# A change to a kernel

A Trainium2 kernel in Tile. Each change is traced through the code before it is run; then its result is given, and at the end why.

## The inputs

From the reference program:

~~~python
D_MODEL = 1024
BATCH = 1
SEQ = 1024
DEPTH = 1
DEC_BATCH = 1
DEC_SEQ = 64
PAST_LEN = 128
CHUNK = 64
RET_HEADS = 8
RET_DK = 64
RET_DV = 64
RET_QK = RET_HEADS * RET_DK
RET_WIDTH = RET_HEADS * RET_DV
RET_THETA = 10000.0
DIFF_HEADS = 4
DIFF_DK = 64
DIFF_DV = 2 * DIFF_DK
DIFF_QK = DIFF_HEADS * 2 * DIFF_DK
DIFF_WIDTH = DIFF_HEADS * DIFF_DV
ROPE_THETA = 500000.0
ROPE_DIM = DIFF_DK // 4
MIX_WIDTH = RET_WIDTH + DIFF_WIDTH
Q_BLOCK = 128
EPS = 1e-6
NEG_BIG = -1e30
IN_SIZES = (RET_QK, RET_QK, RET_WIDTH, RET_WIDTH, DIFF_QK, DIFF_QK, DIFF_WIDTH, DIFF_WIDTH)
IN_SPLITS = tuple(sum(IN_SIZES[:i + 1]) for i in range(len(IN_SIZES) - 1))
IN_WIDTH = sum(IN_SIZES)
kernel_name = 'hybrid_retention_diffattn_stream_step'
_first_inputs = setup_inputs
_narrow_inputs = setup_inputs
_drawn_inputs = setup_inputs
def setup_inputs(seed: int = 0) -> dict:
    key = jax.random.key(seed)
    ks = jax.random.split(key, 15)
    f32 = jnp.float32
    nrm = jax.random.normal
    return {
        'x_prompt': nrm(ks[0], (BATCH, SEQ, D_MODEL), f32),
        'x_sample': nrm(ks[1], (DEC_BATCH, DEC_SEQ, D_MODEL), f32),
        'cache_k': nrm(ks[2], (DEPTH, DEC_BATCH, PAST_LEN, DIFF_HEADS, DIFF_DV), f32),
        'cache_v': nrm(ks[3], (DEPTH, DEC_BATCH, PAST_LEN, DIFF_HEADS, DIFF_DV), f32),
        'state_ret': nrm(ks[4], (DEPTH, DEC_BATCH, RET_HEADS, RET_DK, RET_DV), f32),
        'norm_g': 1.0 + 0.02 * nrm(ks[5], (DEPTH, D_MODEL), f32),
        'w_in': nrm(ks[6], (DEPTH, D_MODEL, IN_WIDTH), f32) * (D_MODEL ** -0.5),
        'w_out': nrm(ks[7], (DEPTH, MIX_WIDTH, D_MODEL), f32) * (MIX_WIDTH ** -0.5),
        'ret_norm_g': 1.0 + 0.02 * nrm(ks[8], (DEPTH, RET_WIDTH), f32),
        'diff_norm_g': 1.0 + 0.02 * nrm(ks[9], (DEPTH, DIFF_DV), f32),
        'lam_q1': 0.1 * nrm(ks[10], (DEPTH, DIFF_DK), f32),
        'lam_k1': 0.1 * nrm(ks[11], (DEPTH, DIFF_DK), f32),
        'lam_q2': 0.1 * nrm(ks[12], (DEPTH, DIFF_DK), f32),
        'lam_k2': 0.1 * nrm(ks[13], (DEPTH, DIFF_DK), f32),
        'final_norm_g': 1.0 + 0.02 * nrm(ks[14], (D_MODEL,), f32),
    }
def setup_inputs(seed=0):
    import zlib
    import numpy as np
    out = dict(_first_inputs(seed))
    spreads = {}
    factors = {}
    for name, (base, spread) in spreads.items():
        noise = np.random.default_rng([zlib.crc32(name.encode()), seed]).standard_normal(out[name].shape)
        drawn = base * np.exp(spread * noise) if base else spread * noise
        out[name] = __import__('jax').numpy.asarray(drawn.astype(out[name].dtype))
    for name, factor in factors.items():
        out[name] = (out[name] * factor).astype(out[name].dtype)
    return out
def setup_inputs(seed=0):
    out = dict(_narrow_inputs(seed))
    wider = {'ret_norm_g': 8.85, 'diff_norm_g': 9.56, 'lam_q1': 12.0, 'final_norm_g': 3.23}
    for name, times in wider.items():
        mean = out[name].mean()
        out[name] = (mean + times * (out[name] - mean)).astype(out[name].dtype)
    return out
def setup_inputs(seed=0):
    import zlib
    import numpy as np
    out = dict(_drawn_inputs(seed))
    spreads = {}
    factors = {}
    for name, (base, spread) in spreads.items():
        noise = np.random.default_rng([zlib.crc32(name.encode()), seed]).standard_normal(out[name].shape)
        drawn = base * np.exp(spread * noise) if base else spread * noise
        out[name] = __import__('jax').numpy.asarray(drawn.astype(out[name].dtype))
    for name, factor in factors.items():
        out[name] = (out[name] * factor).astype(out[name].dtype)
    return out
~~~

## The kernel

This version passes the check below. Parts that the changes do not touch are left out, as marked.

~~~python
import math
from contextlib import ExitStack
import numpy as np
import concourse.bass as bass
import concourse.tile as tile
from concourse import mybir
from concourse.masks import make_identity
from concourse._compat import with_exitstack
F32 = mybir.dt.float32
F32R = mybir.dt.float32r
AF = mybir.ActivationFunctionType
ALU = mybir.AluOpType
AX = mybir.AxisListType
PSUM = bass.MemoryType.PSUM
DRAM = bass.MemoryType.DRAM
D = 1024
SEQ = 1024
NS = 64
PAST = 128
NT = SEQ // 128
KD = D // 128
EPS = 1e-6
NEG_BIG = -1e30
LAMBDA_INIT = 0.8 - 0.6 * math.exp(-0.3 * 0)
RET_H = 8
DIFF_H = 4
WRING = 12
D_QK, D_SPLIT, D_SC, D_SOFT, D_SOFT2, D_WT, D_WT2, D_NORM = 3000, 2600, 1600, 4500, 6000, 1600, 1000, 5000
R_QK, R_T, R_AT, R_NORM = 5500, 1300, 2600, 3500
MIXA = 4
X8 = 4000
# ... lines 32 to 39 stand in the diff
    nc = tc.nc
    pe, act, dve, pool = nc.tensor, nc.scalar, nc.vector, nc.gpsimd
    ctx.enter_context(tc.manual_schedule(engines={mybir.EngineType.PE}))
    class clk:
        t = 0.0
    def mm(out, lhsT, rhs, start, stop):
        n = 1
        for d in rhs.shape[1:]:
            n *= d
        clk.t += max(n, 256) / 2.37 if rhs.dtype == F32R else max(4 * n / 2.35, 214)
        pe.matmul(out, lhsT, rhs, start=start, stop=stop)
    def tr(out, in_):
        n = in_.shape[0]
        clk.t += 109
        pe.transpose(out, in_, ident[:n, :n])
    cp = ctx.enter_context(tc.tile_pool(name="cp", bufs=1))
    xp = ctx.enter_context(tc.tile_pool(name="xp", bufs=1))
    wp = ctx.enter_context(tc.tile_pool(name="wp", bufs=1))
    sp = ctx.enter_context(tc.tile_pool(name="sp", bufs=2))
    ps = ctx.enter_context(tc.tile_pool(name="ps", bufs=2, space=PSUM))
    dp = ctx.enter_context(tc.tile_pool(name="dp", bufs=1, space=DRAM))
    raw_w = {}
    def load_w(g, kk, parts=1):
        r = wp.tile([128, 2, 512], F32, tag="wraw", name=f"wr{g}_{kk}", bufs=WRAW)
        src = I["wg"][g, :, 2 * kk:2 * kk + 2] if g < 8 else I["wo"][g - 8, :, 2 * kk:2 * kk + 2]
        for p in range(parts):
            sl = slice(2 * p // parts, 2 * (p + 1) // parts)
            nc.sync.dma_start(r[:, sl], src[:, sl])
        raw_w[g, kk] = r
    wsp = {}
    def split_w_hi(g, k):
        s = wp.tile([128, 2, 512], F32R, tag="wsp", name=f"ws{g}_{k}", bufs=WRING)
        act.activation(s[:, 0, :], raw_w[g, k // 2][:, k % 2, :], AF.Copy)
        wsp[g, k] = s
    def split_w_lo(g, k, eng):
        s = wsp[g, k]
        eng.tensor_tensor(s[:, 1, :], raw_w[g, k // 2][:, k % 2, :], s[:, 0, :].bitcast(F32), ALU.subtract)
# ... lines 77 to 83 stand in the diff
    m05 = cp.tile([128, 9], F32, name="m05")
    pool.memset(m05, -0.5)
    early = cp.tile([128, 424], F32, name="early")
    nc.scalar.dma_start(early, I["early"])
    ng = early[:, 0:8]
    dcs = early[:, 8:296].rearrange("p (t a d) -> p t a d", t=9, a=2)
    dgn = early[:, 296:424]
    wz = sp.tile([128, 256], mybir.dt.bfloat16, tag="mx", name="wz", bufs=2)
    pool.memset(wz, 0.0)
    wps = ps.tile([128, 512], F32, tag="o", name="wps", bufs=6 - M_BUFS)
    def warm(n):
        for _ in range(n):
            pe.matmul(wps[:, 0:256], wz[:, 0:128], wz, start=True, stop=True)
    warm(WARM)
    def rsq(out, ss, inv_n, n, rows):
        dve.tensor_scalar(out, ss, inv_n, EPS, ALU.mult, ALU.add)
        pool.tensor_tensor(out, out, m05[:rows, :n], ALU.pow)
# ... lines 101 to 159 stand in the diff
    ls = cp.tile([128, 2], F32, name="ls")
    nlam = cp.tile([128, 1], F32, name="nlam")
    lv = lamv.rearrange("p (a b) d -> p a b d", a=2)
    pool.tensor_tensor(lp, lv[:, :, 0, :], lv[:, :, 1, :], ALU.mult)
    dve.tensor_reduce(ls, lp, AX.X, ALU.add)
    act.activation(ls, ls, AF.Exp)
    pool.tensor_tensor(nlam, ls[:, 1:2], ls[:, 0:1], ALU.subtract)
    pool.tensor_scalar(nlam, nlam, -LAMBDA_INIT, None, ALU.add)
    qpads, vpads = [], []
    for b in range(2):
        t = cp.tile([128, 2, 128], F32, name=f"qpad{b}")
        pool.memset(t, 0.0)
        qpads.append(t)
        t = cp.tile([128, 256], F32, name=f"vpad{b}")
        pool.memset(t, 0.0)
        vpads.append(t)
    S = [cp.tile([128, 128], F32, name=f"S{b}") for b in range(2)]
    mixd = dp.tile([7, 128, SEQ + NS], F32, name="mixd")
    state = {}
    done = set()
# ... lines 180 to 195 stand in the diff
                        load_w(g + 1, 2 + k // 2)
                    if k < 4:
                        split_w(g + 1, k + 4)
            if k < KD - 1:
                yield
        for i in tiles:
            z = zz[i]
            if i == 8:
                z = xp.tile([NS, 512], F32, tag="xraw", name=f"zs{g}", bufs=2)
                act.activation(z, zz[i][64:128, :], AF.Copy)
                dve.tensor_tensor(z, z, zz[i][0:64, :], ALU.add)
            state[g, i] = z
    def gate_of(z, i, rows, gn, name):
        th = sp.tile([128, 128], F32, tag="th", name=f"th{name}", bufs=1)
        gt = sp.tile([128, 128], F32, tag="gt", name=f"gt{name}", bufs=3)
        act.activation(th[:rows], z[:rows, 384:512], AF.Tanh, scale=rstdh[:rows, i:i + 1])
        dve.scalar_tensor_tensor(gt[:rows], z[:rows, 384:512], rstdh[:rows, i:i + 1], gn[:rows], ALU.mult, ALU.mult)
        dve.scalar_tensor_tensor(gt[:rows], th[:rows], 1.0, gt[:rows], ALU.add, ALU.mult)
        return gt
    mixbuf = {}
    kbuf, vbuf = {}, {}
    KHH, KLL = {}, {}
    def mix_out(g, i, mx, rows):
        tp = ps.tile([128, 512], F32, tag="m", name=f"mt{g}_{i}", bufs=M_BUFS)
        tr(tp[:, :rows], mx[:rows])
        c, off = i // 2, 128 * (i % 2)
        if off == 0:
            mixbuf[g, c] = sp.tile([128, 256], F32, tag="mixT", name=f"mix{g}_{c}", bufs=5)
        with tc.high_priority(HM):
            act.activation(mixbuf[g, c][:, off:off + rows], tp[:, :rows], AF.Copy)
        done.add((g, i))
        if g < 7 and (i == 8 or i % 2 == 1):
            nc.sync.dma_start(mixd[g][:, 256 * c:256 * c + off + rows], mixbuf[g, c][:, :off + rows])
    def diff_post(g, h, i):
        z = state.pop((g, i))
        rows = 128 if i < 8 else NS
        r = rstd[:rows, i:i + 1]
        nm = f"{g}_{i}"
        if i == 0:
            vbuf[h] = sp.tile([128, NT, 128], F32, tag="vb", name=f"v{h}", bufs=1)
            KHH[h] = sp.tile([128, 2, SEQ], F32R, tag="khh", name=f"khh{h}", bufs=1)
            KLL[h] = sp.tile([128, 2, SEQ], F32R, tag="kll", name=f"kll{h}", bufs=1)
        if i % 4 == 0:
            kbuf[h] = sp.tile([128, 4, 128], F32, tag="kb", name=f"kb{nm}", bufs=1)
        if i < 8:
            kd, vd = kbuf[h][:, i % 4], vbuf[h][:, i]
        else:
            vs = sp.tile([NS, 128], F32, tag="vs", name=f"vs{h}", bufs=1)
# ... lines 244 to 266 stand in the diff
            nc.sync.dma_start(O["v"][h], vbuf[h])
        if i == 8:
# ... lines 269 to 293 stand in the diff
        segs = [blocks[b:b + per] for b in range(0, len(blocks), per)]
        ns = len(segs)
        P = []
        zz = sp.tile([128, 2, 2], F32, tag="zz", name=f"zz{nm}", bufs=2)
        nm_ = sp.tile([128, 2, 2], F32, tag="nm", name=f"nm{nm}", bufs=2)
        for c in range(2):
            p = sp.tile([128, 1024], F32, tag="p", name=f"p{nm}_{c}", bufs=PB)
            P.append(p)
            scs = []
            for n, bl in enumerate(segs):
                a, b = bl[0][0], bl[-1][0] + bl[-1][1]
                sc = ps.tile([128, 512], F32, tag="m", name=f"s{nm}_{c}_{n}", bufs=M_BUFS)
                scs.append((a, b, sc))
                mm(sc[:rows, 0:b - a], qs[:, c, :], khh[:, c, a:b], start=True, stop=False)
                mm(sc[:rows, 0:b - a], qs[:, c, :], kll[:, c, a:b], start=False, stop=True)
                if i < 8 and n == ns - 1:
                    dve.memset(sc[0:64, b - a - 64:b - a], NEG_BIG)
                dve.tensor_reduce(nm_[:rows, n, c:c + 1], sc[:rows, 0:b - a], AX.X, ALU.max, negate=True)
# ... lines 312 to 314 left out
            for n, (a, b, sc) in enumerate(scs):
                act.activation(p[:rows, a:b], sc[:rows, 0:b - a], AF.Exp, bias=mx_, accum_out=zz[:rows, n, c:c + 1])
            if c == 1:
                rel("qs")
            else:
                yield D_SC, {}
        rz = sp.tile([128, 3], F32, tag="rz", name=f"rz{nm}", bufs=3)
        if ns == 2:
            dve.tensor_tensor(zz[:rows, 0], zz[:rows, 0], zz[:rows, 1], ALU.add)
        dve.reciprocal(rz[:rows, 0:2], zz[:rows, 0])
        dve.scalar_tensor_tensor(rz[:rows, 2:3], zz[:rows, 0, 0:1], nlam[:rows], rz[:rows, 1:2], ALU.mult, ALU.mult)
        wt = P[0]
        for b0, bl in enumerate(segs):
            a, b = bl[0][0], bl[-1][0] + bl[-1][1]
            dve.scalar_tensor_tensor(wt[:rows, a:b], P[1][:rows, a:b], rz[:rows, 2:3], P[0][:rows, a:b], ALU.mult, ALU.add)
        rel("p")
        yield D_SOFT if ns == 1 else D_SOFT2, dict(wT=1)
        j = 0
        for b0, bl in enumerate(segs):
            if b0 > 0:
                yield D_WT2, dict(wT=1)
            tp = ps.tile([128, 4, 128], F32, tag="m", name=f"wt{nm}_{b0}", bufs=M_BUFS)
            wT = sp.tile([128, 4, 128], F32, tag="wT", name=f"wT{nm}_{b0}", bufs=2)
            for n, (a, w_) in enumerate(bl):
                tr(tp[:w_, n, :rows], wt[:rows, a:a + w_])
            if b0 == ns - 1:
                rel("p")
            with tc.high_priority(HP):
                if i < 8:
                    nb = len(bl)
                    if b0 == 0:
                        dve.tensor_copy(wT[:, :nb], tp[:, :nb])
                    else:
                        act.activation(wT[:, :nb], tp[:, :nb], AF.Copy)
                else:
                    for n, (a, w_) in enumerate(bl):
                        dve.tensor_copy(wT[:w_, n, :rows], tp[:w_, n, :rows])
            yield D_WT, dict(o=1) if b0 == 0 else {}
            if b0 == 0:
                o = ps.tile([128, 512], F32, tag="o", name=f"o{nm}", bufs=(6 - M_BUFS))
            for n, (a, w_) in enumerate(bl):
                if i < 8:
                    vj = vbuf[h][:, j, :]
                else:
                    vj = cv if j == 0 else vs
                mm(o[:rows, 0:128], wT[:w_, n, :rows], vj, start=(j == 0), stop=(j == len(blocks) - 1))
                j += 1
            rel("wT")
        ss = sp.tile([128, 2], F32, tag="ss", name=f"ss{nm}", bufs=2)
        junk = sp.tile([128, 128], F32, tag="junk", name=f"junk{nm}", bufs=1)
        act.activation(junk[:rows], o[:rows, 0:128], AF.Square, scale=rz[:rows, 0:1], accum_out=ss[:rows, 0:1])
        rsq(ss[:rows, 0:1], ss[:rows, 0:1], 1.0 / 128, 1, rows)
        pool.tensor_tensor(ss[:rows, 1:2], ss[:rows, 0:1], rz[:rows, 0:1], ALU.mult)
        mx = sp.tile([128, 128], F32, tag="mx", name=f"mx{nm}", bufs=2)
        dve.scalar_tensor_tensor(mx[:rows], o[:rows, 0:128], ss[:rows, 1:2], gt[:rows], ALU.mult, ALU.mult)
        rel("gt")
        rel("o")
        yield D_NORM, {}
        mix_out(g, i, mx, rows)
    def ret_post(g, p, i):
        z = state.pop((g, i))
        rows = 128 if i < 8 else NS
        r = rstd[:rows, i:i + 1]
        nm = f"{g}_{i}"
        Sp = S[i // 8]
        if i == 8:
            nc.sync.dma_start(Sp, I["st"][p])
        qk = sp.tile([128, 4, 64], F32, tag="rqk", name=f"rqk{nm}", bufs=2)
        q = qk[:rows]
        dve.scalar_tensor_tensor(q, z[:rows, 0:256].rearrange("p (c d) -> p c d", c=4), r,
                                 dec[:rows, p].unsqueeze(2).to_broadcast([rows, 4, 64]), ALU.mult, ALU.mult)
        vp = vpads[i % 2][:rows]
        v2 = vp.rearrange("p (a b) -> p a b", b=64)[:, 0::3, :]
        act.activation(v2, z[:rows, 256:384].rearrange("p (a b) -> p a b", a=2), AF.Copy, scale=r)
        gt = gate_of(z, i, rows, rgn[:, 128 * p:128 * p + 128], nm)
        ta = sp.tile([128, 2, 4, 64], F32, tag="rta", name=f"rta{nm}", bufs=1)
        C = rcs[:rows, i, 0].unsqueeze(1).to_broadcast([rows, 8, 32])
        pool.tensor_tensor(ta[:rows, 0].rearrange("p a (b d) -> p (a b) d", b=2), q.rearrange("p a (b d) -> p (a b) d", b=2),
                           C, ALU.mult)
        for half in range(2):
            dve.tensor_tensor(ta[:rows, 1, :, 32 * half:32 * half + 32], q[:, :, 32 - 32 * half:64 - 32 * half],
                              rcs[:rows, i, 1 + half].unsqueeze(1).to_broadcast([rows, 4, 32]), ALU.mult)
        dve.tensor_tensor(q, ta[:rows, 0], ta[:rows, 1], ALU.add)
        yield R_QK + (X8 if i == 8 else 0), {}
        T = ps.tile([128, 2, rows], F32, tag="m", name=f"T{nm}", bufs=M_BUFS)
        for c in range(2):
            tr(T[:, c, :], qk[:rows, 2 * c:2 * c + 2].rearrange("p a b -> p (a b)"))
        qT = sp.tile([128, 128], F32, tag="rqT", name=f"rqT{nm}", bufs=2)
        kT = sp.tile([128, 128], F32, tag="rkT", name=f"rkT{nm}", bufs=2)
        qp = qpads[i % 2]
        act.activation(kT[:, :rows], T[:, 1], AF.Copy)
        act.activation(qT[:, :rows], T[:, 0], AF.Copy)
        for hh in range(2):
            act.activation(qp[64 * hh:64 * hh + 64, hh, :rows], T[64 * hh:64 * hh + 64, 0], AF.Copy)
        yield R_T, {}
        sc = ps.tile([128, 512], F32, tag="m", name=f"s{nm}", bufs=M_BUFS)
        s2 = sc[:, :2 * rows].rearrange("p (a b) -> p a b", a=2)
        mm(s2[:rows], kT[:, :rows], qp[:, :, :rows], start=True, stop=True)
        U = sc[:, 256:384]
        mm(U, qk[:rows, 2:4].rearrange("p a b -> p (a b)"), v2, start=True, stop=True)
        at = sp.tile([128, 2, 128], F32, tag="at", name=f"at{nm}", bufs=2)
        dve.tensor_tensor(at[:rows, :, :rows], s2[:rows], caus[:rows, :rows].unsqueeze(1).to_broadcast([rows, 2, rows]),
                          ALU.mult)
        yield R_AT, dict(o=1)
        o = ps.tile([128, 512], F32, tag="o", name=f"o{nm}", bufs=(6 - M_BUFS))
        first = i == 0
        if not first:
            mm(o[:rows, 0:128], qT[:, :rows], Sp, start=True, stop=False)
        for hh in range(2):
            mm(o[:rows, 0:128], at[:rows, hh, :rows], vp[:, 128 * hh:128 * hh + 128],
                      start=(first and hh == 0), stop=(hh == 1))
        rel("rv")
        gcol = gam[:, 0 if i < 8 else 1, p:p + 1]
        if first:
            dve.scalar_tensor_tensor(Sp, U, gcol, bmask, ALU.mult, ALU.mult)
        else:
            dve.tensor_tensor(Sp, Sp, U, ALU.add)
            dve.scalar_tensor_tensor(Sp, Sp, gcol, bmask, ALU.mult, ALU.mult)
# ... lines 433 to 436 left out
        ss = sp.tile([128, 2], F32, tag="ss", name=f"ss{nm}", bufs=2)
        junk = sp.tile([128, 128], F32, tag="junk", name=f"junk{nm}", bufs=1)
        for hh in range(2):
            act.activation(junk[:rows, 64 * hh:64 * hh + 64], o[:rows, 64 * hh:64 * hh + 64], AF.Square,
                           accum_out=ss[:rows, hh:hh + 1])
        rsq(ss[:rows], ss[:rows], 1.0 / 64, 2, rows)
        mx = sp.tile([128, 128], F32, tag="mx", name=f"mx{nm}", bufs=2)
        for hh in range(2):
            sl = slice(64 * hh, 64 * hh + 64)
            dve.scalar_tensor_tensor(mx[:rows, sl], o[:rows, sl], ss[:rows, hh:hh + 1], gt[:rows, sl], ALU.mult, ALU.mult)
        rel("gt")
# ... lines 448 to 454 stand in the diff
    def grab(need):
        if any(free[k] < v for k, v in need.items()):
            return False
        for k, v in need.items():
            free[k] -= v
        return True
# ... lines 461 to 468 stand in the diff
                    continue
                e[0], e[1], e[3] = clk.t + d[0], e[1] + 1, d[1]
            prev = e[1]
        if force and live and not moved:
            raise RuntimeError("the weave is stuck")
# ... lines 474 to 506 stand in the diff
            m = xp.tile([128, 4, 128], F32, tag="xraw", name=f"mraw{i}_{half}", bufs=2)
            src = mixd[4 * half:4 * half + ng_, :, 128 * i:128 * i + rows].rearrange("g p t -> p g t")
            nc.sync.dma_start(m[:, 0:ng_, :rows], src)
            split_x(hi[:, 4 * half:4 * half + ng_], lo[:, 4 * half:4 * half + ng_], m[:, 0:ng_, :rows], dve)
# ... lines 511 to 572 stand in the diff
                if i in (4, 5, 6, 7):
                    if i % 2 == 0:
                        load_w(9, i // 2 - 2)
                    split_w(9, i - 4)
            weave(outproj(n, i))
def _rot(pos, dim, theta):
    f = np.float32
    e = (np.arange(0, dim, 2, dtype=f) / f(dim)).astype(f)
    inv = (f(1) / np.power(np.float64(theta), e.astype(np.float64)).astype(f)).astype(f)
    ang = (pos[:, None] * inv[None, :]).astype(f).astype(np.float64)
    return np.cos(ang).astype(f), np.sin(ang).astype(f)
def _consts():
    f = np.float32
    pos = np.concatenate([np.arange(SEQ), PAST + np.arange(NS), np.zeros(64)]).astype(f)
    def tab(dim, theta):
        c, s = _rot(pos, dim, theta)
        t = np.stack([np.concatenate([c, c], 1), np.concatenate([-s, s], 1)], 1)
        return np.ascontiguousarray(t.reshape(9, 128, 2, dim).transpose(1, 0, 2, 3))
    lg = np.log1p(-np.exp2(-5.0 - np.arange(RET_H)))
    t = np.arange(128)[:, None]
    qd = np.exp(lg[None] * (t + 1.0)).reshape(128, 4, 2)
    kd = (np.exp(lg[None] * (-1.0 - t)) * 0.125).reshape(128, 4, 2)
    dec = np.concatenate([qd, kd], 2).astype(f)
    gam = np.stack([np.exp(lg * 128), np.exp(lg * NS)]).reshape(2, 4, 2)
    gam = np.repeat(gam.transpose(2, 0, 1), 64, axis=0).astype(f)
    hd = np.arange(128) // 64
    bm = (hd[:, None] == hd[None, :]).astype(f)
    ca = (np.arange(128)[:, None] <= np.arange(128)[None, :]).astype(f)
# ... lines 601 to 607 stand in the diff
             v=(4, 128, 8, 128), ks=(4, 64, 128), vs=(4, 64, 128))
def _layout(a):
    w = a["w_in"][0]
    cols, rows = [], []
    for kind, i in GORDER:
        if kind == "D":
            cols.append(np.concatenate([np.arange(b + 128 * i, b + 128 * i + 128) for b in (2048, 2560, 3072, 3584)]))
            rows.append(np.arange(512 + 128 * i, 640 + 128 * i))
        else:
            cols.append(np.concatenate([np.arange(b + 128 * i, b + 128 * i + 128) for b in (0, 512, 1024, 1536)]))
            rows.append(np.arange(128 * i, 128 * i + 128))
    d = {}
    d["wg"] = np.stack([w[:, c].reshape(8, 128, 512).transpose(1, 0, 2) for c in cols])
# ... lines 621 to 627 stand in the diff
    d["ck"] = np.concatenate([ck, ck], 1)
    d["cv"] = a["cache_v"][0, 0].transpose(1, 0, 2)
    st = np.zeros((4, 128, 128), a["state_ret"].dtype)
# ... lines 631 to 637 stand in the diff
    dcs, rest = _consts()
    d["early"] = pack(a["norm_g"][0].reshape(8, 128).T, dcs, a["diff_norm_g"][0])
    d["late"] = pack(*rest, a["ret_norm_g"][0])
    d["lamv"] = np.broadcast_to(np.stack([a[k][0] for k in ("lam_q1", "lam_k1", "lam_q2", "lam_k2")]), (128, 4, 64))
    d["fng"] = np.broadcast_to(a["final_norm_g"], (128, 1024))
    return {k: np.ascontiguousarray(v) for k, v in d.items()}
def kernel(**inputs):
# ... lines 645 to 650 left out
    for k, s in _INS.items():
        assert arrays[k].shape == s and arrays[k].dtype == np.float32, (k, arrays[k].shape)
        ins[k] = nc.dram_tensor(f"in_{k}", s, F32, kind="ExternalInput").ap()
    for k, s in _OUTS.items():
        outs[k] = nc.dram_tensor(f"out_{k}", s, F32, kind="ExternalOutput").ap()
# ... lines 656 to 659 left out
    def blocks(s):
        return np.stack([s[:, :64, :64], s[:, 64:, 64:]], 1).reshape(1, 1, 8, 64, 64)
    k, v = (o[n].transpose(2, 1, 0, 3).reshape(1, 1, SEQ, DIFF_H, 128) for n in "kv")
    ks, vs = (o[n].transpose(1, 0, 2)[None, None] for n in ("ks", "vs"))
    return (o["y"][None], o["ys"][None], blocks(o["stp"]), blocks(o["sts"]), k, v, ks, vs)
~~~

## The check

Each version is built for the chip and then run in the instruction-level simulator with its race detector on. The run must end, and the outputs must be finite and agree with the reference within bounds. A version can fail by a data race, a semaphore race, a deadlock, NaN or inf, wrong values, a read of memory that it has not written, or a refusal by the build. The simulator fills memory that was never written with NaN and refuses most reads of bytes that still belong to an earlier tile. Tile gives a tile its slot at its first write; tiles of one tag take their slots in the order in which the code first writes them, while other ready work may be reordered; a deadlock over slots is found when the kernel is built.

## Change 1, to the kernel above

~~~diff
--- before.py
+++ after.py
@@ -32,8 +32,10 @@
 W_POOL, XDVE, WARM = 340, 9, 24
 HP, HM = 0, 300
 WARM2, WARMK = 0, 2
-WRAW, PB = 3, 3
+WRAW, PB, QB = 3, 3, 3
+SPACE = 4500
 M_BUFS = 5
+N0 = 4
 GORDER = [("R", 0), ("D", 0), ("R", 1), ("D", 1), ("R", 2), ("D", 2), ("R", 3), ("D", 3)]
 @with_exitstack
 def body(ctx, tc, I, O):
@@ -77,7 +79,6 @@
     def split_w(g, k):
         split_w_hi(g, k)
         split_w_lo(g, k, pool if (W_POOL >> g) & 1 else dve)
-    XH, XL, hls = [None] * 9, [None] * 9, {}
     rstd = cp.tile([128, 9], F32, name="rstd")
     rstdh = cp.tile([128, 9], F32, name="rstdh")
     ssx = cp.tile([128, 9], F32, name="ssx")
@@ -101,59 +102,60 @@
     def split_x(hi, lo, xt, eng):
         act.activation(hi, xt, AF.Copy)
         eng.tensor_tensor(lo, xt, hi.bitcast(F32), ALU.subtract)
-    def x_slots(i, name):
-        h = xp.tile([128, KD, 128], F32R, tag="xh", name=f"{name}h{i}", bufs=9)
+    xh = xp.tile([128, 9, KD, 128], F32R, name="xh")
+    xl = xp.tile([128, 8, KD, 128], F32R, name="xl")
+    def x_hilo(i):
         if i < 8:
-            l = xp.tile([128, KD, 128], F32R, tag="xl", name=f"{name}l{i}", bufs=8)
-            return h, l, h, l
-        return h, None, h[:, :, 0:NS], h[:, :, NS:128]
-    def prep_x(i, half):
+            return xh[:, i], xl[:, i]
+        return xh[:, 8, :, 0:NS], xh[:, 8, :, NS:128]
+    xraw = {}
+    def load_x(i, half):
         n = 128 if i < 8 else NS
-        if half == 0:
-            XH[i], XL[i], *hl = x_slots(i, "x")
-            hls[i] = hl
-        hi, lo = hls[i]
         ks = slice(4 * half, 4 * half + 4)
         xt = xp.tile([128, 4, 128], F32, tag="xraw", name=f"xraw{i}_{half}", bufs=2)
-        nc.sync.dma_start(xt[:, :, :n], I["xtp"][i][:, ks] if i < 8 else I["xts"][:, ks])
-        xt = xt[:, :, :n]
-        dve.tensor_tensor(xt, xt, ng[:, ks].unsqueeze(2).to_broadcast([128, 4, n]), ALU.mult)
+        nc.sync.dma_start(xt[:, :, :n], I["xtp"][i - N0][:, ks] if i < 8 else I["xts"][:, ks])
+        xraw[i, half] = xt[:, :, :n]
+    def prep_x(i, half):
+        hi, lo = x_hilo(i)
+        ks = slice(4 * half, 4 * half + 4)
+        xt = xraw.pop((i, half))
+        dve.tensor_tensor(xt, xt, ng[:, ks].unsqueeze(2).to_broadcast([128, 4, xt.shape[2]]), ALU.mult)
         split_x(hi[:, ks], lo[:, ks], xt, dve if i < XDVE else pool)
+    xtok = {}
+    def load_ss(i):
+        rows = 128 if i < 8 else NS
+        xtok[i] = wp.tile([128, D], F32, tag="wraw", name=f"xk{i}", bufs=WRAW)
+        nc.sync.dma_start(xtok[i][:rows], I["xp"][128 * i:128 * i + 128] if i < 8 else I["xs"])
     def prep_ss(i):
         rows = 128 if i < 8 else NS
-        xk = wp.tile([128, D], F32, tag="wraw", name=f"xk{i}", bufs=WRAW)
-        src = I["xp"][128 * i:128 * i + 128] if i < 8 else I["xs"]
-        nc.sync.dma_start(xk[:rows], src)
+        xk = xtok.pop(i)
         act.activation(xk[:rows], xk[:rows], AF.Square, accum_out=ssx[:rows, i:i + 1])
         rsq(rstd[:rows, i:i + 1], ssx[:rows, i:i + 1], 1.0 / D, 1, rows)
         pool.tensor_scalar(rstdh[:rows, i:i + 1], rstd[:rows, i:i + 1], 0.5, None, ALU.mult)
-    for kk in range(4):
-        ks = slice(2 * kk, 2 * kk + 2)
-        xt = xp.tile([128, 2, 2, 128], F32, tag="xraw", name=f"x01_{kk}", bufs=2)
-        nc.sync.dma_start(xt, I["x01"][:, ks])
-        load_w(0, kk, 2 if kk == 0 else 1)
-        split_w_hi(0, 2 * kk)
-        dve.tensor_tensor(xt, xt, ng[:, ks].unsqueeze(2).unsqueeze(3).to_broadcast([128, 2, 2, 128]), ALU.mult)
-        for i in range(2):
-            if kk == 0:
-                XH[i], XL[i], *_ = x_slots(i, "x")
-            act.activation(XH[i][:, ks], xt[:, :, i], AF.Copy)
-            dve.tensor_tensor(XL[i][:, ks], xt[:, :, i], XH[i][:, ks].bitcast(F32), ALU.subtract)
-        split_w_lo(0, 2 * kk, pool)
-        split_w_hi(0, 2 * kk + 1)
-        split_w_lo(0, 2 * kk + 1, dve)
-    prep_ss(0)
-    prep_ss(1)
+    for k in range(KD):
+        xt = xp.tile([128, N0, 128], F32, tag="xraw", name=f"x0_{k}", bufs=2)
+        nc.sync.dma_start(xt, I["x0"][:, k])
+        if k % 2 == 0:
+            load_w(0, k // 2, 2)
+        split_w_hi(0, k)
+        dve.tensor_scalar(xt, xt, ng[:, k:k + 1], None, ALU.mult)
+        hi = xh[:, 0:N0, k]
+        act.activation(hi, xt, AF.Copy)
+        dve.tensor_tensor(xl[:, 0:N0, k], xt, hi.bitcast(F32), ALU.subtract)
+        split_w_lo(0, k, pool if k % 2 else dve)
     ident = cp.tile([128, 128], F32, name="ident")
     make_identity(nc, ident)
     late = cp.tile([128, 1656], F32, name="late")
+    load_ss(0)
     nc.sync.dma_start(late, I["late"])
+    for i in range(1, N0):
+        load_ss(i)
     rcs = late[:, 0:864].rearrange("p (t a d) -> p t a d", t=9, a=3)
     dec = late[:, 864:880].rearrange("p (a b) -> p a b", a=4)
     gam = late[:, 880:888].rearrange("p (a b) -> p a b", a=2)
     bmask, caus, rgn = late[:, 888:1016], late[:, 1016:1144], late[:, 1144:1656]
     lamv = sp.tile([128, 4, 64], F32, tag="rqk", name="lamv", bufs=2)
-    nc.scalar.dma_start(lamv, I["lamv"])
+    nc.sync.dma_start(lamv, I["lamv"])
     dgn8 = dgn
     pool.tensor_scalar(dgn8, dgn, 1.0 - LAMBDA_INIT, None, ALU.mult)
     lp = sp.tile([128, 2, 64], F32, tag="mx", name="lp", bufs=2)
@@ -180,16 +182,16 @@
     def proj(g, tiles):
         zz = {}
         for i in tiles:
-            odd = g == 0 and i == 1
-            zz[i] = ps.tile([128, 512], F32, tag="m" if odd else "z", name=f"z{g}_{i}", bufs=M_BUFS if odd else 2)
+            t = ztag(g, i)
+            zz[i] = ps.tile([128, 512], F32, tag=t, name=f"z{g}_{i}", bufs=M_BUFS if t == "m" else 2)
         for k in range(KD):
             w = wsp[g, k]
             if g == 0 and tiles[0] == 0 and 1 <= k <= WARMK:
                 warm(WARM2)
             for i in tiles:
-                seq = [(XH[i], 0), (XL[i], 0), (XH[i], 1)] if i < 8 else [(XH[i], 0), (XH[i], 1)]
+                seq = [(xh, 0), (xl, 0), (xh, 1)] if i < 8 else [(xh, 0), (xh, 1)]
                 for n, (xx, wi) in enumerate(seq):
-                    mm(zz[i], xx[:, k, :], w[:, wi, :], start=(k == 0 and n == 0),
+                    mm(zz[i], xx[:, i, k], w[:, wi, :], start=(k == 0 and n == 0),
                        stop=(k == KD - 1 and n == len(seq) - 1))
                 if i == 8:
                     if k % 2 == 0 and k < 4:
@@ -244,23 +246,21 @@
             kd, vd = kbuf[h][:NS, 0], vs
             cv = sp.tile([128, 128], F32, tag="cv", name=f"cv{h}", bufs=1)
             nc.sync.dma_start(cv, I["cv"][h])
-        qk = sp.tile([128, 4, 2, 64], F32, tag="qk", name=f"qk{nm}", bufs=2)
+        qk = sp.tile([128, 4, 64], F32, tag="qk", name=f"qk{nm}", bufs=QB)
         q = qk[:rows]
-        act.activation(q, z[:rows, 0:256].rearrange("p (c d) -> p c d", c=4).unsqueeze(2).to_broadcast([rows, 4, 2, 64]),
-                       AF.Copy, scale=r)
+        act.activation(q, z[:rows, 0:256].rearrange("p (c d) -> p c d", c=4), AF.Copy, scale=r)
         act.activation(vd, z[:rows, 256:384], AF.Copy, scale=r)
         gt = gate_of(z, i, rows, dgn8, nm)
         ta = sp.tile([128, 2, 4, 16], F32, tag="ta", name=f"ta{nm}", bufs=2)
-        src = q[:, :, 0, 0:16]
+        src = q[:, :, 0:16]
         C = dcs[:rows, i, 0].unsqueeze(1).to_broadcast([rows, 4, 16])
         Sn = dcs[:rows, i, 1].unsqueeze(1).to_broadcast([rows, 4, 16])
         pool.tensor_tensor(ta[:rows, 0], src, C, ALU.mult)
         for half in range(2):
-            dve.tensor_tensor(ta[:rows, 1, :, 8 * half:8 * half + 8], q[:, :, 0, 8 - 8 * half:16 - 8 * half],
+            dve.tensor_tensor(ta[:rows, 1, :, 8 * half:8 * half + 8], q[:, :, 8 - 8 * half:16 - 8 * half],
                               Sn[:, :, 8 * half:8 * half + 8], ALU.mult)
-        for du in range(2):
-            dve.tensor_tensor(q[:, :, du, 0:16], ta[:rows, 0], ta[:rows, 1], ALU.add)
-        pool.tensor_copy(kd.rearrange("p (c d) -> p c d", c=2), q[:, 2:4, 0, :])
+        dve.tensor_tensor(src, ta[:rows, 0], ta[:rows, 1], ALU.add)
+        pool.tensor_copy(kd.rearrange("p (c d) -> p c d", c=2), q[:, 2:4])
         if i in (3, 7):
             nc.sync.dma_start(O["k"][h, :, i - 3:i + 1], kbuf[h])
         if i == 7:
@@ -269,25 +269,27 @@
             nc.sync.dma_start(O["ks"][h], kd)
             nc.sync.dma_start(O["vs"][h], vs)
         yield D_QK + (X8 if i == 8 else 0), dict(qs=1)
-        T = ps.tile([128, 4, rows], F32, tag="m", name=f"T{nm}", bufs=M_BUFS)
-        for c in range(4):
-            tr(T[:, c, :], qk[:rows, c].rearrange("p a b -> p (a b)"))
+        T = ps.tile([128, 2, rows], F32, tag="m", name=f"T{nm}", bufs=M_BUFS)
+        for c in range(2):
+            tr(T[:, c, :], qk[:rows, 2 * c:2 * c + 2].rearrange("p a b -> p (a b)"))
         qs = sp.tile([128, 2, 128], F32R, tag="qs", name=f"qs{nm}", bufs=1)
         qs = qs[:, :, :rows]
-        act.activation(qs, T[:, 0:2], AF.Copy, scale=0.125)
-        dve.scalar_tensor_tensor(qs[64:128], T[64:128, 0:2], 0.125, qs[64:128].bitcast(F32), ALU.mult, ALU.subtract)
-        if i < 8:
-            khh, kll = KHH[h], KLL[h]
-            o0, nk = 128 * i, 128 * (i + 1)
-        else:
-            khh, kll = KHH[h], KLL[h]
-            o0, nk = PAST, PAST + NS
+        khh, kll = KHH[h], KLL[h]
+        o0, nk = (128 * i, 128 * (i + 1)) if i < 8 else (PAST, PAST + NS)
+        if i == 8:
             ck = sp.tile([128, 2, PAST], F32, tag="rta", name=f"ck{h}", bufs=1)
             nc.sync.dma_start(ck, I["ck"][h])
             act.activation(khh[:, :, 0:PAST], ck, AF.Copy)
             pool.tensor_tensor(kll[:, :, 0:PAST], ck, khh[:, :, 0:PAST].bitcast(F32), ALU.subtract)
-        act.activation(khh[:, :, o0:o0 + rows], T[:, 2:4], AF.Copy)
-        dve.tensor_tensor(kll[:, :, o0:o0 + rows], T[:, 2:4], khh[:, :, o0:o0 + rows].bitcast(F32), ALU.subtract)
+        for c in range(2):
+            own, oth = slice(64 * c, 64 * c + 64), slice(64 - 64 * c, 128 - 64 * c)
+            act.activation(qs[own, c], T[own, 0], AF.Copy, scale=0.125)
+            dve.scalar_tensor_tensor(qs[oth, c], T[own, 0], 0.125, qs[own, c].bitcast(F32), ALU.mult, ALU.subtract)
+            kc = khh[:, c, o0:o0 + rows]
+            act.activation(kc[own], T[own, 1], AF.Copy)
+            act.activation(kc[oth], T[own, 1], AF.Copy)
+            for half in (own, oth):
+                dve.tensor_tensor(kll[half, c, o0:o0 + rows], T[own, 1], kc[own].bitcast(F32), ALU.subtract)
         yield D_SPLIT, dict(p=2)
         blocks = [(128 * j, min(128, nk - 128 * j)) for j in range((nk + 127) // 128)]
         per = len(blocks) if len(blocks) <= 4 else (len(blocks) + 1) // 2
@@ -448,7 +450,7 @@
         rel("o")
         yield R_NORM, {}
         mix_out(g, i, mx, rows)
-    live = []
+    live, last = [], {}
     free = dict(o=(6 - M_BUFS), p=PB, gt=3, qs=1, wT=2, rv=2)
     def rel(name):
         free[name] += 1
@@ -461,8 +463,10 @@
     def pump(force=False):
         prev, moved = 1 << 30, 0
         for e in list(live):
-            if (e[0] <= clk.t or force) and e[1] < prev and grab(e[3]):
+            at = max(e[0], last.get((e[4], e[1]), -1e9) + SPACE)
+            if (at <= clk.t or force) and e[1] < prev and grab(e[3]):
                 moved += 1
+                last[e[4], e[1]] = clk.t
                 d = next(e[2], None)
                 if d is None:
                     live.remove(e)
@@ -474,33 +478,48 @@
     def weave(gen):
         for _ in gen:
             pump()
-    def post(g, kind, idx, i):
-        gen = diff_post(g, idx, i) if kind == "D" else ret_post(g, idx, i)
-        need = dict(gt=1) if kind == "D" else dict(gt=1, rv=1)
-        while not grab(need):
-            pump(True)
-        d = next(gen)
-        live.append([clk.t + d[0], 0, gen, d[1]])
-        pump()
+            start_posts()
+    queue, zfree, posted = [], dict(z=2, m=2), [-1e9]
+    def ztag(g, i):
+        return "m" if g == 0 and i % 4 >= 2 else "z"
+    def start_posts(force=False):
+        while queue:
+            g, kind, idx, i = queue[0]
+            need = dict(gt=1) if kind == "D" else dict(gt=1, rv=1)
+            if not force and clk.t < posted[0] + (SPACE if g == 0 else 0):
+                return
+            if not grab(need):
+                if not force:
+                    return
+                pump(True)
+                continue
+            force = False
+            gen = diff_post(g, idx, i) if kind == "D" else ret_post(g, idx, i)
+            d = next(gen)
+            live.append([clk.t + d[0], 0, gen, d[1], kind])
+            zfree[ztag(g, i)] += 1
+            posted[0] = clk.t
+            queue.pop(0)
     ybuf = {}
     def out_buffers():
-        while live:
+        while live or queue:
+            start_posts()
             pump(True)
         fng = sp.tile([128, D], F32, tag="vb", name="fng", bufs=1)
         nc.sync.dma_start(fng, I["fng"])
         ybuf["g"] = fng
         y = sp.tile([128, 4, 512], F32, tag="khh", name="y0a", bufs=1)
         for i in range(4):
-            ybuf[3 + i] = y[:, i]
+            ybuf[4 + i] = y[:, i]
         y = sp.tile([128, 4, 512], F32, tag="kll", name="y0b", bufs=1)
-        ybuf[7], ybuf[8] = y[:, 0], y[:, 1]
-    yss = cp.tile([128, 9, 2], F32, name="yss")
-    MH, ML = {}, {}
+        ybuf[8], ybuf["l"] = y[:, 0], y[:, 1]
+    yss = cp.tile([128, 9, 3], F32, name="yss")
     def prep_mix(i):
         while (7, i) not in done:
+            start_posts()
             pump(True)
         rows = 128 if i < 8 else NS
-        MH[i], ML[i], hi, lo = x_slots(i, "m")
+        hi, lo = x_hilo(i)
         for half in range(2):
             ks = slice(4 * half, 4 * half + 4)
             ng_ = 4 - half
@@ -511,62 +530,78 @@
         split_x(hi[:, 7], lo[:, 7], mixbuf[7, i // 2][:, 128 * (i % 2):128 * (i % 2) + rows], dve)
     def outproj(n, i):
         rows = 128 if i < 8 else NS
-        sl = slice(512 * n, 512 * n + 512)
+        last = n == 1 and i == 7
         xk = wp.tile([128, 512], F32, tag="wraw", name=f"xr{n}_{i}", bufs=WRAW)
-        nc.sync.dma_start(xk[:rows], (I["xp"][128 * i:128 * i + 128] if i < 8 else I["xs"])[:, sl])
+        nc.sync.dma_start(xk[:rows], (I["xp"][128 * i:128 * i + 128] if i < 8 else I["xs"])[:, 512 * n:512 * n + 512])
         y = ybuf[i] if n == 0 else sp.tile([128, 512], F32, tag="p", name=f"y{i}", bufs=PB)
-        z = ps.tile([128, 512], F32, tag="z", name=f"zo{n}_{i}", bufs=2)
-        for k in range(8):
-            w = wsp[8 + n, k]
-            seq = [(MH[i], 0), (ML[i], 0), (MH[i], 1)] if i < 8 else [(MH[i], 0), (MH[i], 1)]
-            for q_, (xx, wi) in enumerate(seq):
-                mm(z, xx[:, k, :], w[:, wi, :], start=(k == 0 and q_ == 0), stop=(k == 7 and q_ == len(seq) - 1))
-            if i == 8 and n == 0 and k < 4:
-                if k % 2 == 0:
-                    load_w(9, 2 + k // 2)
-                split_w(9, k + 4)
-            yield
-        if i == 8:
-            act.activation(y[:rows], z[64:128], AF.Copy)
-            dve.tensor_tensor(xk[:rows], xk[:rows], y[:rows], ALU.add)
-        dve.tensor_tensor(y[:rows], z[:rows], xk[:rows], ALU.add)
-        act.activation(xk[:rows], y[:rows], AF.Square, accum_out=yss[:rows, i, n:n + 1])
-        last = n == 1 and i == 7
+        halves = [(0, 512)] if not last else [(0, 256), (256, 512)]
+        for hf, (a, b) in enumerate(halves):
+            z = ps.tile([128, 512], F32, tag="z", name=f"zo{n}_{i}_{hf}", bufs=2)
+            for k in range(8):
+                w = wsp[8 + n, k]
+                seq = [(xh, 0), (xl, 0), (xh, 1)] if i < 8 else [(xh, 0), (xh, 1)]
+                for q_, (xx, wi) in enumerate(seq):
+                    mm(z[:, 0:b - a], xx[:, i, k], w[:, wi, a:b], start=(k == 0 and q_ == 0),
+                       stop=(k == 7 and q_ == len(seq) - 1))
+                if i == 8 and n == 0 and k < 4:
+                    if k % 2 == 0:
+                        load_w(9, 2 + k // 2)
+                    split_w(9, k + 4)
+                yield
+            if i == 8:
+                act.activation(y[:rows], z[64:128], AF.Copy)
+                dve.tensor_tensor(xk[:rows], xk[:rows], y[:rows], ALU.add)
+            yy, sl = y[:rows, a:b], slice(512 * n + a, 512 * n + b)
+            dve.tensor_tensor(yy, z[:rows, 0:b - a], xk[:rows, a:b], ALU.add)
+            act.activation(xk[:rows, a:b], yy, AF.Square, accum_out=yss[:rows, i, n + hf:n + hf + 1])
+            if n == 1:
+                yf = ybuf["l"] if last else y
+                (dve if last else pool).tensor_tensor(yf[:rows, a:b], yy, ybuf["g"][:rows, sl], ALU.mult)
         if n == 1:
-            (dve if last else pool).tensor_tensor(y[:rows], y[:rows], ybuf["g"][:rows, sl], ALU.mult)
-            s_ = yss[:rows, i, 0:1]
-            dve.tensor_tensor(s_, s_, yss[:rows, i, 1:2], ALU.add)
+            pool.tensor_tensor(ybuf[i][:rows], ybuf[i][:rows], ybuf["g"][:rows, 0:512], ALU.mult)
+            s_ = ssx[:rows, i:i + 1]
+            dve.tensor_reduce(s_, yss[:rows, i, 0:2 + hf], AX.X, ALU.add)
             rsq(s_, s_, 1.0 / D, 1, rows)
             out = O["y"][128 * i:128 * i + 128] if i < 8 else O["ys"]
-            pool.tensor_tensor(ybuf[i][:rows], ybuf[i][:rows], ybuf["g"][:rows, 0:512], ALU.mult)
             act.activation(ybuf[i][:rows], ybuf[i][:rows], AF.Copy, scale=s_)
-            nc.sync.dma_start(out[:, 0:512], ybuf[i][:rows])
-            dve.tensor_scalar(y[:rows], y[:rows], s_, None, ALU.mult)
-            nc.sync.dma_start(out[:, 512:1024], y[:rows])
+            (nc.scalar if last else nc.sync).dma_start(out[:, 0:512], ybuf[i][:rows])
+            dve.tensor_scalar(yf[:rows], yf[:rows], s_, None, ALU.mult)
+            nc.sync.dma_start(out[:, 512:1024], yf[:rows])
     for g, (kind, idx) in enumerate(GORDER):
-        for tiles in ([[0, 1]] if g == 0 else [[0], [1]]) + [[i] for i in range(2, 9)]:
+        for tiles in ([list(range(N0))] if g == 0 else [[i] for i in range(N0)]) + [[i] for i in range(N0, 9)]:
+            i = tiles[-1]
             if g == 0:
-                for i in [2, 3] if tiles == [0, 1] else [tiles[-1] + 2]:
-                    if i < 9:
-                        prep_x(i, 0)
-                        prep_x(i, 1)
-                        prep_ss(i)
-            i = tiles[-1]
+                nxt = [i + 1, i + 2] if i == N0 - 1 else [i + 2]
+                for t in nxt:
+                    if t < 9:
+                        for half in range(2):
+                            load_x(t, half)
+                            prep_x(t, half)
+                        load_ss(t)
+                for t in tiles:
+                    prep_ss(t)
             if i in (4, 5, 6, 7):
                 if i % 2 == 0:
                     load_w(g + 1, i // 2 - 2)
                 split_w(g + 1, i - 4)
             if g == 7 and i >= 9 - MIXA:
                 prep_mix(i - 9 + MIXA)
+            for i in tiles:
+                while zfree[ztag(g, i)] == 0:
+                    start_posts(True)
+                zfree[ztag(g, i)] -= 1
             weave(proj(g, tiles))
             for i in tiles:
-                post(g, kind, idx, i)
+                queue.append((g, kind, idx, i))
+            start_posts()
+            pump()
     for i in range(3):
-        ybuf[i] = sp.tile([128, 512], F32, tag="qk" if i else "rta", name=f"y0_{i}", bufs=2 if i else 1)
+        ybuf[i] = late[:, 512 * i:512 * i + 512]
+    ybuf[3] = sp.tile([128, 512], F32, tag="rta", name="y0_3", bufs=1)
     for n in range(2):
         for i in (range(9) if n == 0 else [8] + list(range(8))):
             if n == 0 and i < 8:
-                if i == 3:
+                if i == 4:
                     out_buffers()
                 if i + MIXA < 9:
                     prep_mix(i + MIXA)
@@ -601,7 +636,7 @@
     rc = tab(64, 10000.0)
     rc = np.concatenate([rc[:, :, 0:1, :32], rc[:, :, 1:2, :32], rc[:, :, 1:2, 32:]], 2)
     return tab(16, 500000.0), (rc, dec, gam, bm, ca)
-_INS = dict(wg=(8, 128, 8, 512), wo=(2, 128, 8, 512), x01=(128, 8, 2, 128), xtp=(8, 128, 8, 128), xts=(128, 8, 64), xp=(1024, 1024),
+_INS = dict(wg=(8, 128, 8, 512), wo=(2, 128, 8, 512), x0=(128, 8, N0, 128), xtp=(8 - N0, 128, 8, 128), xts=(128, 8, 64), xp=(1024, 1024),
             xs=(64, 1024), early=(128, 424), late=(128, 1656), ck=(4, 128, 2, 128), cv=(4, 128, 128), st=(4, 128, 128),
             lamv=(128, 4, 64), fng=(128, 1024))
 _OUTS = dict(y=(1024, 1024), ys=(64, 1024), stp=(4, 128, 128), sts=(4, 128, 128), k=(4, 128, 8, 128),
@@ -621,7 +656,7 @@
     wo = a["w_out"][0][np.concatenate(rows)].reshape(8, 128, 2, 512)
     d["wo"] = wo.transpose(2, 1, 0, 3)
     x, xs = a["x_prompt"][0], a["x_sample"][0]
-    d["xtp"] = x.reshape(8, 128, 8, 128).transpose(0, 3, 2, 1)
+    d["xtp"] = x[128 * N0:].reshape(8 - N0, 128, 8, 128).transpose(0, 3, 2, 1)
     d["xts"] = xs.reshape(64, 8, 128).transpose(2, 1, 0)
     d["xp"], d["xs"] = x, xs
     ck = a["cache_k"][0, 0].reshape(PAST, 4, 2, 64).transpose(1, 3, 2, 0)
@@ -631,7 +666,7 @@
     sr = a["state_ret"][0, 0].reshape(4, 2, 64, 64)
     st[:, :64, :64], st[:, 64:, 64:] = sr[:, 0], sr[:, 1]
     d["st"] = st
-    d["x01"] = x[:256].reshape(2, 128, 8, 128).transpose(3, 2, 0, 1)
+    d["x0"] = x[:128 * N0].reshape(N0, 128, 8, 128).transpose(3, 2, 0, 1)
     def pack(*parts):
         return np.concatenate([np.broadcast_to(p, (128,) + p.shape[-1:]) if p.ndim == 1 else p.reshape(128, -1)
                                for p in parts], 1)
~~~

### Trace

1. The hunks, in order.
 - Constants: QB=3, SPACE=4500, N0=4.
 - `XH`/`XL`/`hls` go; whole tiles `xh` [128,9,8,128] and `xl` [128,8,8,128] replace tags xh and xl.
 - `load_x`/`prep_x` and `load_ss`/`prep_ss` are split. The prologue prepares four x tiles per k from `x0`. `lamv` moves to the sync queue.
 - `proj` uses `ztag`, so z tiles 2, 3, 6, 7 of g=0 sit in PSUM tag m.
 - `diff_post`: qk becomes [128,4,64] and T [128,2,rows]; qs, khh and kll are filled across partition halves.
 - `pump` gets spacing; `post` becomes a queue with `zfree`.
 - Output: `ybuf` moves to `late`, rta, khh and kll; `yss` gets three columns; tile 7 is done in two halves.
 - Host arrays: x0 and xtp.

2. Space. xh is 9·8·128·4 = 36864 bytes, as nine 4096-byte slots were; xl is 32768, as eight were. qk falls from 2·2048 to 3·1024. yss grows by 36 bytes. PSUM stays 5 m + 2 z + 1 o = 8 banks.

3. Prologue. For k=0, the DMA reads `I["x0"][:, 0]`, shape [128,4,128]. The host array reshapes to (tile, token, k, d) and transposes to (d, k, tile, token), which matches. `xh[:, 0:N0, k]` and `xl[:, 0:N0, k]` are written for k=0..7, so tiles 0–3 are full before proj. `load_w(0, k // 2, 2)` runs at even k, before both splits that use it. Tiles 4..7 read `xtp[i - 4]`, which has four entries. Tile 8 fills columns 0:64 and 64:128 of `xh[:, 8]`, all 128 columns that `xx[:, 8, k]` reads.

4. wraw slots. Does `load_ss` overrun the three slots? In code order the writes are w(0,0..3), xk0, xk1, xk2, xk3, xk4, xk5, and only then `prep_ss(0..3)`. xk3 must wait for the Square on xk0, which comes later in the code. If all queues were strictly in code order this would be a cycle: the load of x4 stands behind xk3 on sync, and the ACT copy of x4 stands before Square(0). Outside PE, ready work may pass. The x4 load needs only an xraw slot, and Square(0) needs only xk0, whose DMA precedes xk3. So xk0 is freed, then xk3 is written, and so on. No wraw reader waits on a later wraw tile. It closes by reordering, with some residual risk.

5. z accounting at g=0. Tiles 0..3 take zfree z 2→0 and m 2→0. Before tile 4, the `start_posts()` after `weave(proj(g, tiles))` starts post 0, whose reads of z0_0 are thus emitted before z0_4. Tile 5 needs post 1, tile 6 post 2, tile 7 post 3, and tile 8 post 4. Each forced call pops one item or pumps until `gt` and `rv` are free.

6. Can tag m starve, PE being in code order? Two slots may be held by queued z tiles. A retention post holds `sc` across the R_AT yield (U is read in the next step), and rv=2 caps that at two. That makes four held, with one slot left. T and mt are read in the step that writes them, so the fifth slot always comes back. Diffusion of D posts starts only after z0_7 was popped, since the queue is in order; then up to two score tiles join two retention ones, four of five. No cycle.

7. Can `pump(True)` raise "stuck"? The oldest entry always satisfies `e[1] < prev`. A retention step releases o in the step that takes it. A D post holds o or wT only at stages a younger post cannot reach past an older live one. SPACE is bypassed by `or force`. `live` entries now have five fields and e[4] is the kind. The boolean `last` in outproj is local and does not touch the dict.

8. qs, khh, kll. T[:,0] holds q component 0 on partitions 0–63 and component 1 on 64–127; T[:,1] holds k likewise.
 - c=0: own=0:64. ACT writes qs[0:64,0]=hi; DVE writes qs[64:128,0]=0.125·T[0:64,0]−hi, the low part.
 - c=1: own=64:128. Hi lies on 64:128, low on 0:64.
 - khh gets hi(k_c) on both halves, both from T[own,1]; kll gets T[own,1]−kc[own] on both.
 The two matmuls sum (hi+lo)·(khi+klo) over 64 dims, whichever half holds which. `ck` is stacked twice on the host, so the cached keys fit too. All reads follow writes.

9. Is the shift of partitions legal? ACT already moves 64:128 to 0:64 in `act.activation(z, zz[i][64:128, :], AF.Copy)`. The new DVE forms have one PSUM and one SBUF input, both starting at own. The Trainium skill's "VectorE: DVE Perf Modes" page ties its hang to two SBUF tensor inputs starting in different quadrants and tracks output quadrants separately; that case does not arise. Its PSUM page allows one PSUM tensor input, which is what is used.

10. Rotary. Both halves of ta[:,1] read q before `dve.tensor_tensor(src, ...)` overwrites columns 0:16; kd then copies q[:, 2:4]. Up to three qk tiles are live, under gt=3 and QB=3.

11. Mix into xh/xl. `prep_mix(0)` runs at g=7, i=5, after the emitted reads of tile 0; Tile orders that write after them. zs7 may hold one xraw slot while its post is queued; mraw tiles rotate through the other.

12. `late` as ybuf[0..2] covers columns 0:1536 of 1656. Do retention readers remain? (6,8) is older than (7,0), has stages 0..3, and a D post cannot pass it while live. prep_mix needs (7,0) done before outproj(0,0), so every reader of rcs, dec, caus and rgn has been emitted.

13. rta, one slot: ybuf[3] lives to the end, and `ck` of (7,8) needs the slot first. ybuf[3] is first written at the end of outproj(0,3), after `prep_mix(7)` waited for (7,7). When (7,7) releases qs in a forced pump, (7,8) at stage 0 grabs it in the same call and writes ck. In the unforced case (7,8) starts no later than early in outproj(0,1), and two outprojs of about 24·216 = 5180 each exceed its 7000. ck is therefore first.

14. z slots at outproj(0,0): the guard before proj(7,8) had z7_6 posted, so at most z7_7 is still held, and z7_8 is freed by its copy. The zo tiles can rotate through the other slot.

15. Output. `out_buffers` at i=4 drains `live or queue` before vb, khh and kll are reused. ybuf[4..7] and [8] are set before use. For i≠7, `yss[.., 0:2]` has columns 0 and 1 written; for i=7, hf=1 gives 0:3, with columns 1 and 2 from the halves. ybuf["l"] receives both halves 0:256 and 256:512 before the scaling. `sl` is 512+a to 512+b, right for fng.

16. Weighing. No certain fault was found. The riskiest access is the oversubscribed wraw write of xk3..xk5, closed by Square(0) depending on nothing behind it once ready work may pass. Next is ck before ybuf[3] on rta, closed by the wait in `prep_mix(7)`. The partition-shifted operands follow. The forecast is a pass, with a slot deadlock as the likeliest alternative.

Verdict before the run: it passes the check (chance of passing: 77 in 100).

### Result

The version deadlocked.

~~~text
DeadlockException: Deadlock detected!
Tile ws3_4_2485 (needed by I-2486, InstActivation from kernel.py::74) is waiting for a slot of tag 'wsp' of pool 'wp' (bufs=12); all of that tag's slots are held by ws2_0_1183, ws2_1_1290, ws2_2_1391, ws2_3_1552, ws2_4_1667, ws2_5_1672, ws2_6_1679, ws2_7_1684, ws3_0_2177, ws3_1_2252, ws3_2_2323, ws3_3_2402.
Tile wr4_1_3169 (needed by I-3170, InstDMACopy from kernel.py::69) is waiting for a slot of tag 'wraw' of pool 'wp' (bufs=3); all of that tag's slots are held by wr3_2_2483, wr3_3_2495, wr4_0_2927.
Tile cv2_5168 (needed by I-5169, InstDMACopy from kernel.py::248) is waiting for a slot of tag 'cv' of pool 'sp' (bufs=1); all of that tag's slots are held by cv1_3492.
Tile mx2_0_2099 (needed by I-2100, InstTensorScalarPtr from kernel.py::448) is waiting for a slot of tag 'mx' of pool 'sp' (bufs=2); all of that tag's slots are held by mx1_7_2076, mx1_8_2087.
If the tiles on a line above must be live at the same time, raise bufs= for their tag or give some of them another tag.
  line 691, in kernel: with _tile.TileContext(nc) as tc:
~~~

## Trying a fix

The `mx` line names the cycle: mx2_0 waits while mx1_7 and mx1_8 hold both slots. Each is written just before the yield of `D_NORM` or `R_NORM` and read by `tr` in `mix_out`, one step later. Nothing counts this interval. `start_posts(True)` leads to `pump(True)`, which ignores times and SPACE, so (1,7), (1,8) and (2,0) can pass the single `o` credit along in one call. mx2_0 holds PSUM `o` until written. The next `o` matmul, or the `tr` of mx2_0, can then stand on PE before the `tr` of mx1_7. The wsp, wraw and cv lines follow from the stopped PE. A repair can count `mx` until its transpose. A credit taken with `o` bounds it at two without more SBUF.

~~~diff
--- before.py
+++ after.py
@@ -221,4 +221,5 @@
         tp = ps.tile([128, 512], F32, tag="m", name=f"mt{g}_{i}", bufs=M_BUFS)
         tr(tp[:, :rows], mx[:rows])
+        rel("mx")
         c, off = i // 2, 128 * (i % 2)
         if off == 0:
@@ -352,5 +353,5 @@
                     for n, (a, w_) in enumerate(bl):
                         dve.tensor_copy(wT[:w_, n, :rows], tp[:w_, n, :rows])
-            yield D_WT, dict(o=1) if b0 == 0 else {}
+            yield D_WT, dict(o=1, mx=1) if b0 == 0 else {}
             if b0 == 0:
                 o = ps.tile([128, 512], F32, tag="o", name=f"o{nm}", bufs=(6 - M_BUFS))
@@ -418,5 +419,5 @@
         dve.tensor_tensor(at[:rows, :, :rows], s2[:rows], caus[:rows, :rows].unsqueeze(1).to_broadcast([rows, 2, rows]),
                           ALU.mult)
-        yield R_AT, dict(o=1)
+        yield R_AT, dict(o=1, mx=1)
         o = ps.tile([128, 512], F32, tag="o", name=f"o{nm}", bufs=(6 - M_BUFS))
         first = i == 0
@@ -452,5 +453,5 @@
         mix_out(g, i, mx, rows)
     live, last = [], {}
-    free = dict(o=(6 - M_BUFS), p=PB, gt=3, qs=1, wT=2, rv=2)
+    free = dict(o=(6 - M_BUFS), p=PB, gt=3, qs=1, wT=2, rv=2, mx=2)
     def rel(name):
         free[name] += 1
~~~

With two credits, a third `mx` write is emitted only after one earlier transpose, so PE no longer waits on a later instruction of its own. No space is added. An older D post at stage 4 may find both credits with younger retention posts at stage 3, but those can still finish. The remaining risks are a second slot cycle hidden so far, the shifted emission order and the `ck` write before `ybuf[3]`. Chance of passing: 77 in 100.

The patched version passed the check.

The run confirms that counting `mx` removes the deadlock and that no second fault shows in the check; the patched version was not run on a chip. It does not show whether the blocked `tr` or an `o` matmul closed the cycle. The patch cures the fault and keeps the change. A two-segment D post takes its credit before its first `o` matmul, two steps before it writes `mx`, so that matmul can be held back while both credits are out.

## Why change 1 failed

The rule is from the code and the message: PE is under `manual_schedule` and keeps code order, and a slot is freed only after its tile's last use. A tile written before a yield and read by PE after it therefore needs a bound on how many are emitted ahead of that read: a credit returned no earlier than that read is emitted, or an order that the code guarantees. The first kernel did not count `mx` either; only the order that its timing produced kept it safe.

On a chip. The build stops while the instructions are being ordered, so no program exists and nothing reaches a chip.

The trace in hindsight. Step 6 went wrong and step 7 stopped short. Step 6 counted tag `m` and ended "No cycle", saying that the fifth slot always comes back, though the transpose into `mt` first waits for its `mx` tile. Step 7 tested whether `pump(True)` raises "stuck", which is the Python bookkeeping and not the slots. Neither visited `mx`. Step 16 repeated the gap: it ranked `wraw`, `rta` and the shifted operands as the risks and forecast a pass. Step 10 used `gt=3` as the bound for live `qk` tiles, which holds, yet `rel("gt")` stands before the last yield, so it does not bound `mx`.

The printed code showed the gap: `bufs=2` on `mx` and no `mx` in `free`. Step 12 noted that a D post cannot pass an older retention post. The converse was not tried: a retention post at stage 3, with `R_NORM` at 3500, can pass D posts at stages 5 and 7, with `D_NORM` at 5000. The change replaced `post` by a queue and added `SPACE`, so the order that the old timing gave had to be derived again.

The `wraw` suspicion of step 4 was not this failure: the waiting `wraw` tile is `wr4_1`, long after the prologue.

To carry over. When a change alters when interleaved generators advance on an engine kept in code order, list every tag whose tile lives across a yield and check that a counter released after its last reader is emitted, or an order that the code guarantees, bounds it. Try a younger short generator overtaking an older long one.
